# A change to a kernel

A Trainium2 kernel in raw Bass. Each change is traced through the code before it is run; then its result is given, and at the end why.

## The inputs

From the reference program:

~~~python
D_MODEL = 2048
BATCH = 1
SEQ = 512
DEPTH = 1
HEAD_DIM = 128
GDN_HEADS = 8
GDN_WIDTH = GDN_HEADS * HEAD_DIM
GDN_CONV = 4
GDN_CHUNK = 64
MOBA_HEADS = 8
MOBA_WIDTH = MOBA_HEADS * HEAD_DIM
MOBA_BLOCK = 256
MOBA_TOPK = 3
MOBA_QCHUNK = 32
ROPE_THETA = 10000.0
EPS = 1e-6
N_BRANCH = 2
SPLIT_SIZES = [3 * GDN_WIDTH, GDN_WIDTH, GDN_HEADS, GDN_HEADS,
               3 * MOBA_WIDTH, MOBA_WIDTH, N_BRANCH * D_MODEL]
SPLIT_POINTS = [int(s) for s in np.cumsum(SPLIT_SIZES)[:-1]]
IN_COLS = int(sum(SPLIT_SIZES))
kernel_name = "hybrid_gdn_moba_gated_merge"
_drawn_inputs = setup_inputs
def setup_inputs(seed: int = 0) -> dict:
    key = jax.random.key(seed)
    ks = jax.random.split(key, 14)
    f32 = jnp.float32
    x = jax.random.normal(ks[0], (BATCH, SEQ, D_MODEL), f32)
    norm_w = 1.0 + 0.02 * jax.random.normal(ks[1], (DEPTH, D_MODEL), f32)
    w_in = jax.random.normal(ks[2], (DEPTH, D_MODEL, IN_COLS), f32) * D_MODEL ** -0.5
    gdn_conv_w = jax.random.normal(ks[3], (DEPTH, GDN_CONV, 3 * GDN_WIDTH), f32) * GDN_CONV ** -0.5
    gdn_a_log = jnp.log(jax.random.uniform(ks[4], (DEPTH, GDN_HEADS), f32, 1.0, 16.0))
    dt = jnp.exp(jax.random.uniform(ks[5], (DEPTH, GDN_HEADS), f32, np.log(1e-3), np.log(1e-1)))
    gdn_dt_bias = dt + jnp.log(-jnp.expm1(-dt))
    gdn_norm_w = 1.0 + 0.02 * jax.random.normal(ks[6], (DEPTH, HEAD_DIM), f32)
    moba_q_norm_w = 1.0 + 0.02 * jax.random.normal(ks[7], (DEPTH, HEAD_DIM), f32)
    moba_k_norm_w = 1.0 + 0.02 * jax.random.normal(ks[8], (DEPTH, HEAD_DIM), f32)
    w_out_gdn = jax.random.normal(ks[9], (DEPTH, GDN_WIDTH, D_MODEL), f32) * GDN_WIDTH ** -0.5
    w_out_moba = jax.random.normal(ks[10], (DEPTH, MOBA_WIDTH, D_MODEL), f32) * MOBA_WIDTH ** -0.5
    w_o = jax.random.normal(ks[11], (DEPTH, D_MODEL, D_MODEL), f32) * D_MODEL ** -0.5
    return {"x": x, "norm_w": norm_w, "w_in": w_in, "gdn_conv_w": gdn_conv_w,
            "gdn_a_log": gdn_a_log, "gdn_dt_bias": gdn_dt_bias, "gdn_norm_w": gdn_norm_w,
            "moba_q_norm_w": moba_q_norm_w, "moba_k_norm_w": moba_k_norm_w,
            "w_out_gdn": w_out_gdn, "w_out_moba": w_out_moba, "w_o": w_o}
def setup_inputs(seed=0):
    import zlib
    import numpy as np
    out = dict(_drawn_inputs(seed))
    spreads = {}
    factors = {'norm_w': 5.157, 'gdn_norm_w': 8.0, 'moba_q_norm_w': 8.0, 'moba_k_norm_w': 8.0}
    for name, (base, spread) in spreads.items():
        noise = np.random.default_rng([zlib.crc32(name.encode()), seed]).standard_normal(out[name].shape)
        drawn = base * np.exp(spread * noise) if base else spread * noise
        out[name] = __import__('jax').numpy.asarray(drawn.astype(out[name].dtype))
    for name, factor in factors.items():
        out[name] = (out[name] * factor).astype(out[name].dtype)
    return out
~~~

## The kernel

This version passes the check below. Parts that the changes do not touch are left out, as marked.

~~~python
from contextlib import ExitStack
import numpy as np
import concourse.bass as bass
from concourse import mybir
F32 = mybir.dt.float32
F32R = mybir.dt.float32r
ALU = mybir.AluOpType
ACT = mybir.ActivationFunctionType
AX_X = mybir.AxisListType.X
P = 128
D = 2048
T = 512
NT = T // P
KT = D // P
H = 8
W = H * P
EPS = 1e-6
# ... lines 18 to 24 left out
SCALE = float(P) ** -0.5
LNSCALE = float(np.log(SCALE))
STRIPES = (("gk", COL_GDN + W), ("gq", COL_GDN), ("gv", COL_GDN + 2 * W), ("gz", COL_GDN + 3 * W),
# ... lines 28 to 36 left out
(C_ID, C_TRIU, C_DMASK, C_CMASK, C_STRICT, C_M16, C_L32, C_L64) = range(8)
NCONST = 8
(HC_G, HC_CG, HC_B, HC_NB, HC_NBE, HC_KD, HC_GL) = range(7)
NHC = 7
R_CONV, R_GW, R_QW, R_KW = 0, 96, 97, 98
# ... lines 42 to 56 stand in the diff
 p3_done resid x3_loaded out_stored
""".split()
def hybrid_layer(nc, x, norm_w, w_in, gdn_conv_w, gdn_a_log, gdn_dt_bias, gdn_norm_w, moba_q_norm_w,
                 moba_k_norm_w, w_out_gdn, w_out_moba, w_o, consts, rope, out):
    xs = x[0]
# ... lines 62 to 68 left out
    ctx = ExitStack()
    with ctx:
        def sb(name, shape, dt=F32, at=ctx):
            return at.enter_context(nc.sbuf_tensor(name, shape, dt))
        s = {n: ctx.enter_context(nc.semaphore(n)) for n in SEMS}
        bank = [ctx.enter_context(nc.psum_tensor(f"bank{i}", [P, 512], F32)) for i in range(8)]
        PJ = bank[0:2]
        G0, G1, G2 = bank[2:5]
        A0, A1, A2 = bank[5:8]
        h_hi = sb("h_hi", [P, KT, T], F32R)
        h_lo = sb("h_lo", [P, KT, T], F32R)
# ... lines 80 to 87 stand in the diff
        lnscale = sb("lnscale", [P, 1])
        sg = sb("sg", [P, 2, 2, T])
        mgt = sb("mgt", [P, 2, T])
        baT = sg[:4 * H, 0, 0, :]
        ab = mgt[:, 1, P:P + NT * 2 * H].rearrange("p (t c) -> p t c", t=NT)
# ... lines 93 to 95 left out
        area = ExitStack()
        tmp = ExitStack()
        w16 = sb("w16", [P, KT, 2 * H], at=tmp)
        w16s = sb("w16_split", [P, KT, 2, 2 * H], F32R, at=tmp)
        rows = sb("rows", [P, P], at=tmp)
        xt = sb("x_tiles", [P, NT, D], at=tmp)
# ... lines 102 to 115 stand in the diff
        qkT = sb("qkT", [P, T], at=area)
        st = [sb(f"state{i}", [P, P], at=area) for i in range(2)]
        zA = sb("zA", [P, T], at=area)
        hcol = sb("hcol", [P, NHC, NT], at=area)
# ... lines 120 to 126 stand in the diff
        qr = sb("q_rope", [P, T], at=area)
        vT = sb("vT", [P, T], at=area)
        stat = sb("softmax_stats", [P, 4, NT], at=area)
        cst = sb("cst", [P, NCONST, P], at=area)
        area.close()
        late = ExitStack()
        act_raw = sb("act_raw", [P, 2, D], at=ctx)
        o_split = sb("o_split", [P, OCH, 2, 4, T], F32R, at=late)
        late.close()
        x3 = sb("x_residual", [P, NT, 512], at=ctx)
        y3 = sb("out_tiles", [P, NT, 512], at=ctx)
        def o_hi(o):
            return o_split[:, o // 4, 0, o % 4, :]
        def o_lo(o):
# ... lines 141 to 143 left out
        Eg, L2, Yt = w2_, w2_, w2_
        dTs, L4 = w0_, w0_
        Up, U2, XTt = w1_, w1_, w1_
        Ud, U4, vn = w3_, w3_, w3_
        Ld, L8, o1 = w4_, w4_, w4_
        Ln = lm[0]
        probs = [bv, pr1]
        dest = {"gk": rawc["gk"][:, 4:], "gq": rawc["gq"][:, 4:], "gv": rawc["gv"][:, 4:], "gz": zA[:],
                "bk": pt[:, 0, :], "bq": pt[:, 1, :], "bv": bv[:], "bz": zB[:]}
# ... lines 153 to 166 left out
        def _(sp):
# ... lines 168 to 175 left out
            sp.dma_start(w16[:], w_in3[:, :, COL_BETA:COL_BETA + 2 * H]).then_inc(s["w16_loaded"], 16)
# ... lines 177 to 180 left out
            def load(n, slot, src):
                sp.dma_start(raw[slot][:].rearrange("p (k c) -> p k c", k=src.shape[1]), src)\
# ... lines 183 to 192 left out
            for row, src in ((R_CONV, gdn_conv_w[0].rearrange("j (c p) -> (j c) p", p=P)),
                             (R_GW, gdn_norm_w), (R_QW, moba_q_norm_w), (R_KW, moba_k_norm_w)):
                sp.dma_start(rows[row:row + src.shape[0], :], src).then_inc(s["rows_loaded"], 16)
# ... lines 196 to 199 left out
            sp.wait_ge(s["x_T"], 4 * NT)
# ... lines 201 to 231 left out
                    if kc == 1:
                        sp.wait_ge(s["win_done"], N3)
                        sp.wait_ge(s["resid"], eb * NT + (NT + 1))
                        sp.dma_start(x3[:], xs.rearrange("(t p) d -> p t d", p=P)[:, :, bass.ds(eb * 512, 512)])\
                            .then_inc(s["x3_loaded"], 16)
# ... lines 237 to 243 stand in the diff
                part = xt[:, t, X_SPLIT:]
                pool.wait_ge(s["x_rstd"], t + 1)
                pool.tensor_scalar(part, part, rsx[:, t:t + 1], None, ALU.mult).then_inc(s["x_rs"], 1)
                pool.wait_ge(s["x_rs"], t + 1)
                pool.tensor_tensor(part, part, nw[:, X_SPLIT:], ALU.mult).then_inc(s["x_scaled_b"], 1)
            pool.wait_ge(s["ba_mm"], 1)
            for k in ("gk", "gq", "gv"):
                pool.memset(rawc[k][:, 0:4], 0.0).then_inc(s["pads"], 1)
            def head(h, p):
# ... lines 253 to 264 left out
                for c, r in ((0, kr), (1, qr)):
                    pool.wait_ge(s["b_n"], 2 * h + c + 1)
                    pool.wait_ge(s["s_mm"], 4 * h)
                    pool.tensor_tensor(r[:], pt[:, c, :], cos, ALU.mult).then_inc(s["b_cos"], 1)
                pool.wait_ge(s["o_2"], h + 1)
                pool.dma_start(o_dram[bass.ds(h, 1)].rearrange("o p t -> p (o t)"), o1[:]).then_inc(s["o_out"], 16)
# ... lines 271 to 280 left out
            pool.wait_ge(s["o_out"], 16 * H)
# ... lines 282 to 306 left out
        def _(pe):
# ... lines 308 to 333 left out
            def four(ps, lhsT, rhs):
                for t in range(NT):
                    mm = pe.matmul(ps[:, tile4(t)], lhsT[:, tile4(t)], rhs[:, tile4(t)], start=True, stop=True)
                return mm
            def turn(ps, src):
                for t in range(NT):
                    mm = pe.transpose(ps[:, tile4(t)], src[:, tile4(t)], ident)
                return mm
            def cgrow(h):
                pe.wait_ge(s["hcol"], h + 1)
                pe.wait_ge(s["st"], 3 * h)
                for t in range(NT):
# ... lines 346 to 356 stand in the diff
            def kk(h):
                pe.wait_ge(s["cg_eg"], h + 1)
                four(G2, cv["gk"], cv["gk"]).then_inc(s["kk_mm"], 1)
            def qk(h):
                pe.wait_ge(s["norm"], 2 * h + 2)
                four(G1, cv["gk"], cv["gq"]).then_inc(s["qk_mm"], 1)
            def UT(h):
                pe.wait_ge(s["kkd"], h + 1)
                pe.wait_ge(s["kdec"], h + 1)
                turn(G0, Up).then_inc(s["UT_mm"], 1)
# ... lines 367 to 369 left out
            def n1(h):
# ... lines 371 to 373 left out
                four(G0, Ud, Ld)
                four(G1, Ld, Ud).then_inc(s["n1_mm"], 1)
            def n2(h):
# ... lines 377 to 379 left out
                four(G0, U2, L2)
                four(G1, L2, U2)
                four(G2, L2, xa).then_inc(s["n2_mm"], 1)
            def n3(h):
# ... lines 384 to 386 left out
                four(G0, U4, L4)
# ... lines 388 to 392 left out
            def vTs(h):
                pe.wait_ge(s["silu"], 3 * h + 3)
                pe.wait_ge(s["U4"], h + 1)
                turn(G1, cv["gv"]).then_inc(s["vT_mm"], 1)
            def ma(h, k):
                src = (xb, xa, xb)[k]
                if k == 0:
                    pe.wait_ge(s["X8"], h + 1)
                    pe.wait_ge(s["L8"], h + 1)
                    pe.wait_ge(s["vb"], h + 1)
                elif k == 1:
                    pe.wait_ge(s["X"], 3 * h + k)
                if k < 2:
                    pe.wait_ge((s["L32m"], s["L64m"])[k], h + 1)
                    four(G0, lm[k + 1], src)
                    mm = turn(G1, src)
                else:
                    for t in range(NT):
                        a, b = tile4h(t)
                        pe.matmul(G0[:P // 2, b], Ln[P // 2:, a], src[P // 2:, b], start=True, stop=True)
                    for t in range(NT):
                        a, b = tile4h(t)
                        mm = pe.transpose(G1[:P // 2, a], src[:P // 2, a], ident[:P // 2, :P // 2])
# ... lines 416 to 426 left out
            def kS(h, t):
                pe.wait_ge(s["st"], 3 * h + t)
                pe.matmul(G1[:, :P], cv["gk"][:, tile4(t)], st[(t - 1) % 2][:], start=True, stop=True)\
                    .then_inc(s["ks_mm"], 1)
            def vnew(h, t):
                if t == 0:
                    pe.wait_ge(s["vb"], h + 1)
                    pe.wait_ge(s["X"], 3 * h + 3)
                else:
                    pe.wait_ge(s["vbk"], 3 * h + t)
                pe.matmul(G1[:, :P], xb[:, tile4(t)], vb[:, tile4(t)], start=True, stop=True).then_inc(s["vn_mm"], 1)
            def outs_(h, t):
                pe.wait_ge(s["vn"], 4 * h + t + 1)
                if t < NT - 1:
                    pe.wait_ge(s["kdec"], h + 1)
                    pe.matmul(G2[:, :P], kdec[:, tile4(t)], vn[:, tile4(t)], start=True, stop=True)\
                        .then_inc(s["st_mm"], 1)
                if t == 0:
                    pe.wait_ge(s["qkd"], h + 1)
                    pe.wait_ge(s["qdec"], h + 1)
                else:
                    pe.matmul(G0[:, tile4(t)], st[(t - 1) % 2][:], qdec[:, tile4(t)], start=True, stop=False)
# ... lines 449 to 461 stand in the diff
                turn(A2, bv).then_inc(s["bvT_mm"], 1)
            def scores(h, t):
                pe.wait_ge(s["b_rope"], 2 * h + 2)
                if t >= 2:
# ... lines 466 to 469 left out
            def pTs(h, t):
                pe.wait_ge(s["s_norm"], 4 * h + t + 1)
                if t == 0:
                    pe.wait_ge(s["bvT"], h + 1)
                else:
                    pe.wait_ge(s["pT"], 4 * h + t)
                for k in range(t + 1):
                    mm = pe.transpose(A2[:, tile4(k)], probs[t % 2][:, tile4(k)], ident)
                mm.then_inc(s["pT_mm"], 1)
            def pv(h):
                pe.wait_ge(s["pT"], 4 * h + 4)
                for k in range(NT):
                    mm = pe.matmul(A0[:, k * P:], vT[:, tile4(k)], pt[:, k, k * P:],
                                   start=(k == 0), stop=(k == NT - 1))
                mm.then_inc(s["pv_mm"], 1)
            def head(h, p):
                def win(w, a, b):
                    window(h * NW + w, w % 2, a, b)
# ... lines 488 to 506 left out
                else:
                    beta_alpha_T()
                    win(1, 0, 7)
                    cumulate()
# ... lines 511 to 524 stand in the diff
                qk(h)
                win(3, 1, 4)
                n1(h)
                win(3, 4, 7)
                n2(h)
# ... lines 530 to 556 left out
                b_ss(h, 0)
# ... lines 558 to 561 left out
                win(5, 11, 14)
                outs_(h, 1)
                win(5, 14, 16)
                kS(h, 2)
                win(6, 0, 2)
# ... lines 567 to 582 stand in the diff
                tok = slice(half * T // 2, (half + 1) * T // 2)
                for k in range(KT):
                    wk = w16s[:, k, :, :].rearrange("p b c -> p (b c)")
                    pe.matmul(A1[:4 * H, tok], wk, h_hi[:, k, tok], start=(k == 0), stop=False)
                    mm = pe.matmul(A1[:4 * H, tok], wk, h_lo[:, k, tok], start=False, stop=(k == KT - 1))
                return mm
            def beta_alpha_T():
                pe.wait_ge(s["ba_copied"], 1)
                for t in range(NT):
                    mm = pe.transpose(A0[:, t * 4 * H:(t + 1) * 4 * H], baT[:, tile4(t)], ident[:4 * H, :4 * H])
                mm.then_inc(s["ba_T"], 1)
            def cumulate():
                pe.wait_ge(s["consts"], 16)
# ... lines 596 to 602 stand in the diff
                for q in range(4):
                    g = 4 * t + q
                    if q in (0, 3):
                        pe.wait_ge((s["x_scaled_a"], s["x_scaled_b"])[q // 3], t + 1)
                    if g >= 4:
                        pe.wait_ge(s["x_lo"], g - 3)
                    for k in range(4):
                        mm = pe.transpose(xbank[q][:, tile4(k)], xt[:, t, (4 * q + k) * P:(4 * q + k + 1) * P], ident)
                    mm.then_inc(s["x_T"], 1)
# ... lines 612 to 615 left out
            pe.transpose(A2[:, :P], rows[:], ident).then_inc(s["rows_T"], 1)
            pe.wait_ge(s["w16_lo"], 1)
            pe.wait_ge(s["x_lo"], 8)
# ... lines 619 to 622 left out
            pe.wait_ge(s["x_lo"], 16)
            beta_alpha(1).then_inc(s["ba_mm"], 1)
# ... lines 625 to 655 left out
            ybank = ((G0, G1), (A0, A1))
            def y(n, slot, u):
                pe.wait_ge(s["lo_ready"], n + 1)
                for b in range(2):
                    pe.wait_ge(s["act_lo"], 2 * b + 2)
                    ps = ybank[u][b]
                    for k in range(H):
                        c = slice((b * H + k) * P, (b * H + k + 1) * P)
                        o = b * H + k
                        pe.matmul(ps[:], w_hi[slot][:, c], o_hi(o), start=(k == 0), stop=False)
                        pe.matmul(ps[:], w_hi[slot][:, c], o_lo(o), start=False, stop=False)
                        mm = pe.matmul(ps[:], w_lo[slot][:, c], o_hi(o), start=False, stop=(k == H - 1))
# ... lines 668 to 704 left out
        def _(act):
            loaded = (s["raw_loaded0"], s["raw_loaded1"])
            act.preload_act_table_set("natural_log_exp_and_others")
            def split(n, slot, at, halves=None):
# ... lines 709 to 713 left out
                act.activation(w_hi[slot][:], raw[slot][:], ACT.Copy).then_inc(s["hi_ready"], 1)
            def sigmoid(ap, sem, n):
                act.activation(ap, ap, ACT.Exp, scale=-1.0).then_inc(sem, 1)
# ... lines 717 to 719 left out
                act.activation(ap, ap, ACT.Exp, scale=-1.0).then_inc(sem, 1)
            def evac(h, w):
                name = STRIPES[w][0]
                act.wait_ge(s["win_done"], h * NW + w + 1)
                if not (isinstance(h, int) and h == 0):
                    if name in ("gk", "gq"):
                        act.wait_ge(s["norm"], 2 * h + w - 1)
                    elif name == "gv":
                        act.wait_ge(s["silu"], 3 * h)
                    elif name == "gz":
                        act.wait_ge(s["o_2"], h)
                    elif name == "bk":
                        act.wait_ge(s["pv_mm"], h)
                    elif name == "bv":
                        act.wait_ge(s["pT_mm"], 4 * h)
                act.activation(dest[name], PJ[w % 2][:], ACT.Copy).then_inc(s["win_evac"], 1)
# ... lines 736 to 739 left out
                act.activation(dT[:], dT[:], ACT.Exp).then_inc(s["cg_dt"], 1)
            def silu(h, c):
                act.wait_ge(s["clampd"], 3 * h + c + 1)
                sigmoid(rawc[("gk", "gq", "gv")[c]][:, 4:], s["sig"], 9 * h + 3 * c)
            def sq(h, c):
# ... lines 745 to 750 stand in the diff
                act.activation(r, (G0, G1)[c][:], ACT.Ln, bias=eps[:, 0:1]).then_inc(s["rn_ln"], 1)
                act.wait_ge(s["rn_ln"], 2 * h + c + 1)
                if c == 0:
                    act.activation(r, r, ACT.Exp, scale=-0.5).then_inc(s["rn"], 1)
                else:
                    act.activation(r, r, ACT.Exp, scale=-0.5, bias=lnscale[:, 0:1]).then_inc(s["rn"], 1)
            def n1(h):
                act.wait_ge(s["n1_mm"], h + 1)
                act.wait_ge(s["qdec"], h + 1)
                act.activation(L2[:], G0[:], ACT.Copy).then_inc(s["L2"], 1)
            def n2(h):
                act.wait_ge(s["n2_mm"], h + 1)
                act.activation(L4[:], G0[:], ACT.Copy).then_inc(s["L4"], 1)
                act.activation(U4[:], G1[:], ACT.Copy).then_inc(s["U4"], 1)
            def n3(h):
                act.wait_ge(s["n3_mm"], h + 1)
                act.activation(L8[:], G0[:], ACT.Copy).then_inc(s["L8"], 1)
            def ma(h, k):
                act.wait_ge(s["ma_mm"], 3 * h + k + 1)
                if k < 2:
                    act.activation(Yt[:], G0[:], ACT.Copy).then_inc(s["Y"], 1)
                else:
                    act.activation(corner(Yt, 1), corner(G0, 1), ACT.Copy).then_inc(s["Y"], 1)
            def vnew(h, t):
                act.wait_ge(s["vn_mm"], 4 * h + t + 1)
                act.activation(vn[:, tile4(t)], G1[:, :P], ACT.Copy).then_inc(s["vn"], 1)
# ... lines 777 to 782 stand in the diff
                act.wait_ge(s["o_ln"], h + 1)
                act.activation(onorm[:], onorm[:], ACT.Exp, scale=-0.5).then_inc(s["o_rn"], 1)
            def zsig(h, b):
                act.wait_ge(s["zclamp"], 2 * h + b + 1)
                sigmoid(zt[:], s["zsig"], 6 * h + 3 * b)
            def b_sq(h, c):
                act.wait_ge(s["win_evac"], NW * h + 5 + c)
                if c == 0:
                    act.wait_ge(s["pv_mm"], h)
# ... lines 792 to 797 stand in the diff
                act.wait_ge(s["b_ln"], 2 * h + c + 1)
                act.activation(pt[:, 2, :], pt[:, 2, :], ACT.Exp, scale=-0.5).then_inc(s["b_rn"], 1)
            def softmax(h, t):
                act.wait_ge(s["s_nmax"], 4 * h + t + 1)
                if t >= 2:
                    act.wait_ge(s["pT_mm"], 4 * h + t - 1)
                elif t == 0:
                    act.wait_ge(s["bvT_mm"], h + 1)
                n = (t + 1) * P
                act.activation(probs[t % 2][:, :n], (A0, A1)[t % 2][:, :n], ACT.Exp, scale=SCALE,
                               bias=stat[:, 1, t:t + 1], accum_out=stat[:, 2, t:t + 1]).then_inc(s["s_exp"], 1)
            def pTc(h, t):
                act.wait_ge(s["pT_mm"], 4 * h + t + 1)
                act.activation(pt[:, 0:t + 1, tile4(t)],
                               A2[:, :(t + 1) * P].rearrange("p (k c) -> p k c", c=P), ACT.Copy).then_inc(s["pT"], 1)
# ... lines 813 to 819 left out
            def head(h, p):
                if p is not None:
                    evac(p, NW - 1)
                    split_next(h, 0)
                    cgrow(h)
                if p is not None:
# ... lines 826 to 832 left out
                    evac(h, 0)
# ... lines 834 to 836 left out
                    silu(h, 0)
                    sq(h, 0)
                else:
                    evac(h, 0)
                    decay_steps()
                    split_next(h, 1)
                    silu(h, 0)
# ... lines 844 to 846 left out
                evac(h, 1)
                split_next(h, 2)
                rnorm(h, 0)
                silu(h, 1)
                sq(h, 1)
                rnorm(h, 1)
                evac(h, 2)
# ... lines 854 to 856 left out
                silu(h, 2)
                n3(h)
                evac(h, 3)
                split_next(h, 4)
                ma(h, 0)
                zsig(h, 0)
                ma(h, 1)
                ma(h, 2)
                evac(h, 4)
# ... lines 866 to 886 stand in the diff
                    act.wait_ge(s["x_sq"], t)
                act.activation(xsq[:], xt[:, t, :], ACT.Square, accum_out=ssx[:, t:t + 1]).then_inc(s["x_sq"], 1)
                act.wait_ge(s["x_sq"], t + 1)
                act.activation(rsx[:, t:t + 1], ssx[:, t:t + 1], ACT.Ln, scale=1.0 / D, bias=eps[:, 0:1])\
                    .then_inc(s["x_ln"], 1)
                act.wait_ge(s["x_ln"], t + 1)
                act.activation(rsx[:, t:t + 1], rsx[:, t:t + 1], ACT.Exp, scale=-0.5).then_inc(s["x_rstd"], 1)
            def x_hi(t):
                for q in range(4):
                    act.wait_ge(s["x_T"], 4 * t + q + 1)
                    act.activation(h_hi[:, 4 * q:4 * q + 4, tile4(t)], q4((G0, G1, G2, A0)[q]), ACT.Copy)\
                        .then_inc(s["x_hi"], 1)
            x_rstd(0)
            x_rstd(1)
            x_hi(0)
            x_rstd(2)
            x_hi(1)
            act.wait_ge(s["w16_loaded"], 16)
            act.activation(w16s[:, :, 0, :], w16[:], ACT.Copy).then_inc(s["w16_hi"], 1)
            x_rstd(3)
            x_hi(2)
            split(0, 0, 1)
            x_hi(3)
            split(1, 1, 1)
            def decay_steps():
                act.wait_ge(s["ba_step"], 2)
                sigmoid(ba[:, 0], s["ba_step"], 2)
                act.wait_ge(s["ba_step"], 5)
                act.activation(ba[:, 2], ba[:, 1], ACT.Abs).then_inc(s["ba_step"], 1)
                act.wait_ge(s["ba_step"], 6)
                act.activation(ba[:, 2], ba[:, 2], ACT.Exp, scale=-1.0).then_inc(s["ba_step"], 1)
                act.wait_ge(s["ba_step"], 7)
                act.activation(ba[:, 2], ba[:, 2], ACT.Ln, bias=1.0).then_inc(s["ba_step"], 1)
                act.activation(alog, alog, ACT.Exp).then_inc(s["ba_step"], 1)
            def decay_exps():
                act.wait_ge(s["ba_step"], BA_G + 3)
                act.activation(ba[:, 3], ba[:, 3], ACT.Exp).then_inc(s["ba_step"], 1)
                act.activation(ba[:, 4], ba[:, 1], ACT.Exp).then_inc(s["ba_step"], 1)
                act.activation(ba[:, 2], ba[:, 2], ACT.Exp).then_inc(s["ba_step"], 1)
            act.wait_ge(s["ba_mm"], 1)
            act.activation(baT, A1[:4 * H, :], ACT.Copy).then_inc(s["ba_copied"], 1)
# ... lines 928 to 932 left out
            evac(last, NW - 1)
# ... lines 934 to 944 left out
            def act_split(c, dst, count=4):
                act.wait_ge((s["act_loaded0"], s["act_loaded1"])[c % 2], 16 * (c // 2 + 1))
                act.activation(dst.rearrange("p k t -> p (k t)"), act_raw[:, c % 2, :count * T],
                               ACT.Copy).then_inc(s["act_hi"], 1)
# ... lines 949 to 975 left out
            def last_hi(u):
                act.wait_ge(s["mg"], KT - 1 + u)
                act.activation(h_hi[:, KT - 2 + u, :], mgt[:, u, :], ACT.Copy).then_inc(s["last_hi"], 1)
# ... lines 979 to 992 left out
        def _(dve):
            def split(n, slot):
                dve.wait_ge(s["hi_ready"], n + 1)
                dve.tensor_tensor(w_lo[slot][:], raw[slot][:], w_hi[slot][:].bitcast(F32), ALU.subtract)\
# ... lines 997 to 1000 left out
            def cgrow(h):
                dve.wait_ge(s["cgrow_mm"], h + 1)
                dve.wait_ge(s["cg_dts"], h)
                for t in range(NT):
                    dve.scalar_tensor_tensor(dT[:, tile4(t)], G2[:, tile4(t)], hcol[:, HC_CG, t:t + 1],
                                             cst[:, C_DMASK, :], ALU.subtract, ALU.add).then_inc(s["cg_arg"], 1)
            def conv(h, c):
                name, col = (("gk", H), ("gq", 0), ("gv", 2 * H))[c]
                r, y = rawc[name], cv[name]
                dve.wait_ge(s["win_evac"], h * NW + c + 1)
                dve.wait_ge((s["ks_mm"], s["qk_mm"], s["vT_mm"])[c], (3 * h, h, h)[c])
# ... lines 1012 to 1014 left out
                dve.tensor_scalar(y[:], r[:, 4:4 + T], tap(3), None, ALU.mult).then_inc(s["conv"], 1)
                for j in range(3):
                    dve.wait_ge(s["conv"], n + j + 1)
                    dve.scalar_tensor_tensor(y[:], r[:, 1 + j:1 + j + T], tap(j), y[:], ALU.mult, ALU.add)\
                        .then_inc(s["conv"], 1)
                dve.wait_ge(s["conv"], n + 4)
                dve.tensor_scalar(r[:, 4:], y[:], LEAST, None, ALU.max).then_inc(s["clampd"], 1)
            def silu(h, c):
# ... lines 1023 to 1028 stand in the diff
                dve.tensor_tensor(cv[name][:], cv[name][:], rawc[name][:, 4:], ALU.mult).then_inc(s["norm"], 1)
            def kT(h):
                dve.wait_ge(s["kT_mm"], h + 1)
                dve.wait_ge(s["st_mm"], 3 * h)
                dve.tensor_tensor(q4(kdec), q4(G0), hcb(HC_KD), ALU.mult).then_inc(s["kdec"], 1)
# ... lines 1034 to 1038 left out
            def UT(h):
                dve.wait_ge(s["UT_mm"], h + 1)
                dve.wait_ge(s["ma_mm"], 3 * h)
                dve.tensor_tensor(q4(Ln), q4(G0), hcb(HC_NB), ALU.mult).then_inc(s["Ln"], 1)
            def LT(h):
                dve.wait_ge(s["LT_mm"], h + 1)
                dve.wait_ge(s["o_mm"], 4 * h)
                dve.tensor_tensor(q4(Ud), q4(G2), over(cst[:, C_M16, :]), ALU.mult).then_inc(s["Ud"], 1)
                dve.wait_ge(s["o_out"], 16 * h)
# ... lines 1048 to 1050 left out
            def qk(h):
                dve.wait_ge(s["cg_dt"], h + 1)
                dve.wait_ge(s["qk_mm"], h + 1)
                dve.tensor_tensor(qkT[:], G1[:], dT[:], ALU.mult).then_inc(s["qkd"], 1)
                dve.wait_ge(s["cg_eg"], h + 1)
                dve.wait_ge(s["norm"], 2 * h + 2)
                dve.tensor_tensor(qdec[:], cv["gq"][:], Eg[:], ALU.mult).then_inc(s["qdec"], 1)
            def n1(h):
                dve.wait_ge(s["n1_mm"], h + 1)
                dve.tensor_copy(U2[:], G1[:]).then_inc(s["U2"], 1)
            def n2(h):
                dve.wait_ge(s["n2_mm"], h + 1)
                dve.wait_ge(s["X1"], h + 1)
                dve.wait_ge(s["vn_mm"], 4 * h)
# ... lines 1065 to 1073 left out
            def vTs(h):
                dve.wait_ge(s["vT_mm"], h + 1)
                dve.tensor_tensor(q4(vb), q4(G1), hcb(HC_B), ALU.mult).then_inc(s["vb"], 1)
            def ma(h, k):
                dve.wait_ge(s["ma_mm"], 3 * h + k + 1)
                if k < 2:
                    dve.tensor_copy(XTt[:], G1[:]).then_inc(s["XT"], 1)
                else:
                    dve.tensor_copy(corner(XTt, 0), corner(G1, 0)).then_inc(s["XT"], 1)
# ... lines 1083 to 1091 left out
            def kS(h, t):
                dve.wait_ge(s["ks_mm"], 3 * h + t)
                dve.wait_ge(s["vb"], h + 1)
                dve.scalar_tensor_tensor(vb[:, tile4(t)], G1[:, :P], hcol[:, HC_NBE, t:t + 1], vb[:, tile4(t)],
                                         ALU.mult, ALU.add).then_inc(s["vbk"], 1)
            def state(h, t):
                dve.wait_ge(s["st_mm"], 3 * h + t + 1)
                if t == 0:
                    dve.tensor_copy(st[0][:], G2[:, :P]).then_inc(s["st"], 1)
                else:
# ... lines 1102 to 1107 stand in the diff
                    .then_inc(s["o_1"], 1)
                dve.wait_ge(s["o_1"], h + 1)
                dve.wait_ge(s["zs"], 2 * h + 1)
                dve.tensor_tensor(o1[:], o1[:], zA[:], ALU.mult).then_inc(s["o_2"], 1)
            def zclamp(h, b):
                dve.wait_ge(s["win_evac"], h * NW + (4, 8)[b])
                dve.tensor_scalar(zt[:], (zA, zB)[b][:], LEAST, None, ALU.max).then_inc(s["zclamp"], 1)
            def zmul(h, b):
# ... lines 1116 to 1121 stand in the diff
                lo, hi = slice(0, P // 2), slice(P // 2, P)
                dve.wait_ge(s["b_rn"], 2 * h + c + 1)
                dve.scalar_tensor_tensor(x_, x_, chan[:, w:w + 1], pt[:, 2, :], ALU.mult, ALU.mult)\
                    .then_inc(s["b_n"], 1)
                dve.wait_ge(s["b_n"], 2 * h + c + 1)
# ... lines 1127 to 1129 left out
                dve.tensor_tensor(pt[lo, 3, :], pt[hi, c, :], cossin[hi, 1, :], ALU.mult).then_inc(s["b_sinlo"], 1)
                dve.tensor_tensor(pt[hi, 3, :], pt[lo, c, :], cossin[lo, 1, :], ALU.mult).then_inc(s["b_sinhi"], 1)
                dve.wait_ge(s["b_sinlo"], 2 * h + c + 1)
                dve.wait_ge(s["b_sinhi"], 2 * h + c + 1)
                dve.wait_ge(s["b_cos"], 2 * h + c + 1)
                dve.tensor_tensor(r[:], r[:], pt[:, 3, :], ALU.add).then_inc(s["b_rope"], 1)
            def bvTs(h):
                dve.wait_ge(s["bvT_mm"], h + 1)
                dve.wait_ge(s["pv_mm"], h)
                dve.tensor_copy(vT[:], A2[:]).then_inc(s["bvT"], 1)
            def softmax_max(h, t):
                ps = (A0, A1)[t % 2]
                dve.wait_ge(s["s_mm"], 4 * h + t + 1)
                dve.tensor_tensor(ps[:, tile4(t)], ps[:, tile4(t)], cst[:, C_CMASK, :], ALU.add)\
                    .then_inc(s["s_mask"], 1)
                dve.wait_ge(s["s_mask"], 4 * h + t + 1)
                dve.tensor_reduce(stat[:, 0, t:t + 1], ps[:, :(t + 1) * P], AX_X, ALU.max).then_inc(s["s_max"], 1)
# ... lines 1147 to 1159 left out
            def head(h, p):
                n = h * NW
                if p is None:
                    decays()
                    dve.wait_ge(s["pads"], 3)
                    conv(h, 0)
# ... lines 1166 to 1171 stand in the diff
                else:
                    columns(h)
                    split(n + 1, 1)
                    cgrow(h)
                    softmax_max(p, 0)
# ... lines 1177 to 1181 left out
                    softmax_norm(p, 1)
                    softmax_max(p, 3)
                    softmax_norm(p, 2)
                    softmax_norm(p, 3)
                    conv(h, 0)
# ... lines 1187 to 1198 stand in the diff
                qk(h)
                split(n + 4, 0)
                n1(h)
                conv(h, 2)
                n2(h)
                silu(h, 2)
# ... lines 1205 to 1209 left out
                split(n + 5, 1)
                zmul(h, 0)
                mb(h, 0)
                ma(h, 1)
                mb(h, 1)
# ... lines 1215 to 1220 stand in the diff
                state(h, 1)
# ... lines 1222 to 1229 stand in the diff
            dve.sem_inc(s["resid"], NT + 1)
            dve.wait_ge(s["nw_loaded"], 16)
            def x_scale(t):
                dve.wait_ge(s["x_rstd"], t + 1)
                dve.scalar_tensor_tensor(xt[:, t, :X_SPLIT], xt[:, t, :X_SPLIT], rsx[:, t:t + 1],
                                         nw[:, :X_SPLIT], ALU.mult, ALU.mult).then_inc(s["x_scaled_a"], 1)
            def x_lo(t):
                for q in range(4):
                    dve.wait_ge(s["x_hi"], 4 * t + q + 1)
                    dve.tensor_tensor(h_lo[:, 4 * q:4 * q + 4, tile4(t)], q4((G0, G1, G2, A0)[q]),
                                      h_hi[:, 4 * q:4 * q + 4, tile4(t)].bitcast(F32), ALU.subtract)\
                        .then_inc(s["x_lo"], 1)
            x_scale(0)
            x_scale(1)
            x_lo(0)
            x_scale(2)
            x_lo(1)
            dve.wait_ge(s["w16_hi"], 1)
            dve.tensor_tensor(w16s[:, :, 1, :], w16[:], w16s[:, :, 0, :].bitcast(F32), ALU.subtract).then_inc(s["w16_lo"], 1)
            x_scale(3)
            x_lo(2)
            dve.wait_ge(s["rows_T"], 1)
            dve.tensor_copy(chan[:], A2[:, :P]).then_inc(s["rows_ready"], 1)
            split(0, 0)
            x_lo(3)
            split(1, 1)
            dve.wait_ge(s["rows_ready"], 1)
            def decays():
                dve.wait_ge(s["ba_T"], 1)
                dve.wait_ge(s["ab_loaded"], 32)
                parts = A0[:, :NT * 4 * H].rearrange("p (t b c) -> p t b c", t=NT, b=2)
                dve.tensor_copy(ab, parts[:, :, 0, :]).then_inc(s["ab_sum"], 1)
                dve.wait_ge(s["ab_sum"], 1)
                dve.tensor_tensor(ab, ab, parts[:, :, 1, :], ALU.add).then_inc(s["ab_sum"], 1)
                dve.wait_ge(s["ab_sum"], 2)
                dve.tensor_scalar(ba[:, 0], ab[:, :, 0:H], LEAST, None, ALU.max).then_inc(s["ba_step"], 1)
                dve.tensor_tensor(ba[:, 1], ab[:, :, H:2 * H], dtb.unsqueeze(1).broadcast_to([P, NT, H]), ALU.add)\
                    .then_inc(s["ba_step"], 1)
                dve.wait_ge(s["ba_step"], 9)
                dve.scalar_tensor_tensor(ba[:, 3], ba[:, 1], 0.0, ba[:, 2], ALU.max, ALU.add)\
                    .then_inc(s["ba_step"], 1)
                dve.wait_ge(s["ba_step"], 10)
                dve.scalar_tensor_tensor(ba[:, 5], ba[:, 3], -1.0, alog.unsqueeze(1).broadcast_to([P, NT, H]),
                                         ALU.mult, ALU.mult).then_inc(s["ba_step"], 1)
            def cumulated():
                dve.wait_ge(s["cg_mm"], 1)
                cg = A2[:, :NT * H].rearrange("p (t h) -> p t h", t=NT)
                gl = A2[:, NT * H:2 * NT * H].rearrange("p (t h) -> p t h", t=NT)
                dve.tensor_copy(ba[:, 1], cg).then_inc(s["ba_step"], 1)
                dve.tensor_copy(ba[:, 2], gl).then_inc(s["ba_step"], 1)
                dve.wait_ge(s["ba_step"], 13)
                dve.tensor_tensor(ba[:, 3], ba[:, 2], ba[:, 1], ALU.subtract).then_inc(s["ba_step"], 1)
            def head_columns():
                dve.wait_ge(s["ba_step"], 17)
                dve.tensor_tensor(ba[:, 4], ba[:, 4], ba[:, 0], ALU.mult).then_inc(s["ba_step"], 1)
                dve.wait_ge(s["ba_step"], 18)
                for kind, b in ((HC_G, 5), (HC_CG, 1), (HC_B, 0), (HC_KD, 3), (HC_GL, 2)):
                    dve.tensor_copy(hc[:, :, kind, :], ba[:, b].rearrange("p t h -> p h t")).then_inc(s["hc_set"], 1)
                for kind, b in ((HC_NB, 0), (HC_NBE, 4)):
                    dve.tensor_scalar(hc[:, :, kind, :], ba[:, b].rearrange("p t h -> p h t"), -1.0, None, ALU.mult)\
                        .then_inc(s["hc_set"], 1)
                dve.wait_ge(s["hc_set"], NHC)
# ... lines 1292 to 1297 left out
            def act_split(c, src, dst, count=4):
                dve.wait_ge(s["act_hi"], c + 1)
                dve.tensor_tensor(dst.rearrange("p k t -> p (k t)"), act_raw[:, c % 2, :count * T],
                                  src.rearrange("p k t -> p (k t)").bitcast(F32), ALU.subtract)\
                    .then_inc(s["act_lo"], 1)
            def merge(n, u, j):
                dve.wait_ge(s["win_done"], n + 1)
                dve.wait_ge(s["g_sig"], 6 * j + 6)
                a, b = ((G0, G1), (A0, A1))[u]
# ... lines 1307 to 1348 left out
            def last_lo(u):
                dve.wait_ge(s["last_hi"], u + 1)
                dve.tensor_tensor(h_lo[:, KT - 2 + u, :], mgt[:, u, :], h_hi[:, KT - 2 + u, :].bitcast(F32),
                                  ALU.subtract).then_inc(s["last_lo"], 1)
# ... lines 1353 to 1395 left out
def kernel(**inputs):
# ... lines 1397 to 1403 left out
    for name, a in arrays.items():
        args.append(nc.dram_tensor(name, a.shape, mybir.dt.from_np(a.dtype), kind="ExternalInput").ap())
# ... lines 1406 to 1409 left out
~~~

## The check

Each version is built for the chip and then run in the instruction-level simulator with its race detector on. The run must end, and the outputs must be finite and agree with the reference within bounds. A version can fail by a data race, a semaphore race, a deadlock, NaN or inf, wrong values, a read of memory that it has not written, or a refusal by the build. The simulator fills memory that was never written with NaN and refuses most reads of bytes that still belong to an earlier tile. The race detector takes semaphore waits and drains, with what follows from them, as order. Queue order serves between TensorE's matmuls and transposes, except in the row-tile case below; on another engine it does not order a compute instruction's write after an earlier compute instruction's read, whatever the distance. It also counts as data races, when nothing orders them, two engines on one PSUM bank and 32-partition quadrant, reads included; two matmuls from different row tiles of one tiling mode into one bank and quadrant; and two Pool instructions in which different Q7 cores both read or both write the same 16 partitions, the cores being counted from each operand's start partition. A wait on an engine's compute instruction covers its earlier compute instructions. Most reads of SBUF or PSUM bytes last written under another tensor's name are refused, padding included.

## Change 1, to the kernel above

~~~diff
--- before.py
+++ after.py
@@ -42,15 +42,15 @@
 SEMS = """
  ident_loaded consts rope_loaded nw_loaded rows_loaded rows_set rows_T rows_ready ab_loaded
  x_loaded0 x_loaded1 x_loaded2 x_loaded3 x_sq x_ln x_rstd x_rs x_scaled_a x_scaled_b
- x_T x_hi x_lo w16_loaded w16_hi w16_lo ba_mm ba_copied ba_T ab_sum ba_step cg_mm hc_set ones_set pads
+ x_T x_hi x_lo w16_loaded w16_hi w16_lo ba_mm ba_copied ba_T ab_sum ba_step cg_mm hc_set ones_set ones_r pads
  raw_loaded0 raw_loaded1 y_loaded0 y_loaded1 hi_ready lo_ready win_done win_evac
  hcol cgrow_mm cg_arg cg_eg cg_dt cg_dts
- conv clampd sig silu sqd ss_mm rn_ln rn norm
+ conv clampd sig silu sqd sq_hi sq_lo ss_mm rn_ln rn norm
  kT_mm kdec kk_mm kkd qk_mm qkd qdec UT_mm Ln LT_mm Ud Ld X1 L32m L64m
  n1_mm L2 U2 n2_mm X2 L4 U4 n3_mm X4 L8 n4_mm X8 ma_mm Y XT mb_mm X
- vT_mm vb ks_mm vbk vn_mm vn st_mm st o_mm o_sq o_ss o_ln o_rn o_1 o_2 o_out
+ vT_mm vb ks_mm vbk vn_mm vn st_mm st o_mm o_sq o_hi o_lo o_ss o_ln o_rn o_1 o_2 o_out
  zclamp zsig zs
- b_sq b_ss b_ln b_rn b_n b_cos b_sinlo b_sinhi b_rope bvT_mm bvT
+ b_sq b_hi b_lo b_ss b_ln b_rn b_n b_cos b_sinlo b_sinhi b_rope bvT_mm bvT
  s_mm s_mask s_max s_nmax s_exp s_rec s_norm pT_mm pT pv_mm ob ob_out
  g_evac g_sig ya yb mg mg_out
  act_loaded0 act_loaded1 act_hi act_lo last_hi last_lo
@@ -80,8 +80,9 @@
         raw = [sb(f"w_raw{i}", [P, D]) for i in range(2)]
         w_hi = [sb(f"w_hi{i}", [P, D], F32R) for i in range(2)]
         w_lo = [sb(f"w_lo{i}", [P, D], F32R) for i in range(2)]
-        ones = sb("ones", [P, P])
-        mean = sb("mean", [P, P])
+        ones_f = sb("ones_f", [P, P])
+        ones = sb("ones", [P, P], F32R)
+        mean = sb("mean", [P, P], F32R)
         chan = sb("chan", [P, P])
         hc = sb("hc", [P, H, NHC, NT])
         eps = sb("eps", [P, 1])
@@ -102,14 +103,23 @@
         nw = sb("norm_w_rows", [P, D], at=tmp)
         xsq = sb("x_square", [P, D], at=tmp)
         tmp.close()
-        rawc = {k: sb(f"raw_{k}", [P, T + 4], at=area) for k in ("gk", "gq", "gv")}
+        def sb_both(name, shape):
+            rounded = ExitStack()
+            r = sb(name + "_r", shape, F32R, at=rounded)
+            rounded.close()
+            return sb(name, shape, at=area), r
+        rawc, rawc_r = {}, {}
+        for k in ("gk", "gq", "gv"):
+            rawc[k], rawc_r[k] = sb_both(f"raw_{k}", [P, T + 4])
         cv = {k: sb(f"conv_{k}", [P, T], at=area) for k in ("gk", "gq", "gv")}
         dT = sb("decayT", [P, T], at=area)
-        w0_, w1_, w2_, w3_, w4_ = [sb(f"work{i}", [P, T], at=area) for i in range(5)]
+        w0_ = sb("work0", [P, T], at=area)
+        w1_, w1_r = sb_both("work1", [P, T])
+        w2_, w3_, w4_ = [sb(f"work{i}", [P, T], at=area) for i in range(2, 5)]
         xa = sb("inv_a", [P, T], at=area)
         xb = sb("inv_b", [P, T], at=area)
         lm = [sb(f"lower{i}", [P, T], at=area) for i in range(3)]
-        onorm = sb("out_norm", [P, T], at=area)
+        onorm, onorm_r = sb_both("out_norm", [P, T])
         kdec = sb("k_decay", [P, T], at=area)
         vb = sb("v_beta", [P, T], at=area)
         qdec = sb("q_decay", [P, T], at=area)
@@ -120,7 +130,7 @@
         cossin = sb("cossin", [P, 2, T], at=area)
         zB = sb("zB", [P, T], at=area)
         zt = sb("z_tmp", [P, T], at=area)
-        pt = sb("pt", [P, 4, T], at=area)
+        pt, pt_r = sb_both("pt", [P, 4, T])
         bv = sb("bv", [P, T], at=area)
         pr1 = sb("probs1", [P, T], at=area)
         kr = sb("k_rope", [P, T], at=area)
@@ -237,7 +247,7 @@
         @block.gpsimd
         def _(pool):
             pool.memset(rows[:], 0.0).then_inc(s["rows_set"], 1)
-            for tile, value in ((ones, 1.0), (mean, 1.0 / P), (eps, EPS), (lnscale, LNSCALE)):
+            for tile, value in ((ones_f, 1.0), (eps, EPS), (lnscale, LNSCALE)):
                 pool.memset(tile[:], value).then_inc(s["ones_set"], 1)
             pool.wait_ge(s["nw_loaded"], 16)
             for t in range(NT):
@@ -346,11 +356,13 @@
                     mm = pe.matmul(G2[:, tile4(t)], hcol[:, HC_G, t:t + 1].broadcast_to([P, P]), triu,
                                    start=True, stop=True)
                 mm.then_inc(s["cgrow_mm"], 1)
+            def channel_sum(ps, factor, hi, lo):
+                pe.matmul(ps[:], factor[:], hi, start=True, stop=False)
+                return pe.matmul(ps[:], factor[:], lo, start=False, stop=True)
             def ss(h, c):
-                pe.wait_ge(s["sqd"], 2 * h + c + 1)
+                pe.wait_ge(s["sq_lo"], 2 * h + c + 1)
                 pe.wait_ge((s["o_1"], s["o_ln"])[c], h)
-                pe.matmul((G0, G1)[c][:], ones[:], rawc[("gk", "gq")[c]][:, 4:], start=True, stop=True)\
-                    .then_inc(s["ss_mm"], 1)
+                channel_sum((G0, G1)[c], ones, onorm_r[:], rawc_r[("gk", "gq")[c]][:, 4:]).then_inc(s["ss_mm"], 1)
             def kT(h):
                 pe.wait_ge(s["norm"], 2 * h + 1)
                 turn(G0, cv["gk"]).then_inc(s["kT_mm"], 1)
@@ -449,13 +461,13 @@
                 pe.matmul(G0[:, tile4(t)], vn[:, tile4(t)], qkT[:, tile4(t)], start=(t == 0), stop=True)\
                     .then_inc(s["o_mm"], 1)
             def gnorm(h):
-                pe.wait_ge(s["o_sq"], h + 1)
-                pe.matmul(G1[:], mean[:], onorm[:], start=True, stop=True).then_inc(s["o_ss"], 1)
+                pe.wait_ge(s["o_lo"], h + 1)
+                channel_sum(G1, mean, w1_r[:], onorm_r[:]).then_inc(s["o_ss"], 1)
             def b_ss(h, c):
-                pe.wait_ge(s["b_sq"], 2 * h + c + 1)
+                pe.wait_ge(s["b_lo"], 2 * h + c + 1)
                 if c == 0:
                     pe.wait_ge(s["pT"], 4 * h)
-                pe.matmul(A2[:], mean[:], pt[:, 2, :], start=True, stop=True).then_inc(s["b_ss"], 1)
+                channel_sum(A2, mean, pt_r[:, 3, :], pt_r[:, 2, :]).then_inc(s["b_ss"], 1)
             def bvTs(h):
                 pe.wait_ge(s["win_evac"], NW * h + 7)
                 pe.wait_ge(s["b_ln"], 2 * h + 2)
@@ -511,14 +523,16 @@
                     win(1, 7, 14)
                     cgrow(h)
                     win(1, 14, 16)
+                win(2, 0, 3)
                 ss(h, 0)
-                win(2, 0, 6)
+                win(2, 3, 9)
                 kT(h)
                 kk(h)
-                win(2, 6, 11)
+                win(2, 9, 12)
+                UT(h)
+                win(2, 12, 14)
                 ss(h, 1)
-                UT(h)
-                win(2, 11, 15)
+                win(2, 14, 15)
                 LT(h)
                 win(2, 15, 16)
                 win(3, 0, 1)
@@ -567,16 +581,17 @@
                 vnew(h, 2)
                 win(6, 2, 4)
                 outs_(h, 2)
-                b_ss(h, 1)
                 win(6, 4, 7)
                 kS(h, 3)
+                b_ss(h, 1)
                 win(6, 7, 10)
                 vnew(h, 3)
                 win(6, 10, 13)
                 outs_(h, 3)
                 win(6, 13, 16)
+                win(7, 0, 1)
                 gnorm(h)
-                win(7, 0, 4)
+                win(7, 1, 4)
                 bvTs(h)
                 win(7, 4, 16)
             def beta_alpha(half):
@@ -596,7 +611,7 @@
                 pe.wait_ge(s["ba_step"], BA_G)
                 g = mgt[:, 0, 5 * NT * H:6 * NT * H]
                 pe.matmul(A2[:, :NT * H], triu, g, start=True, stop=True)
-                pe.matmul(A2[:, NT * H:2 * NT * H], ones[:], g, start=True, stop=True).then_inc(s["cg_mm"], 1)
+                pe.matmul(A2[:, NT * H:2 * NT * H], ones_f[:], g, start=True, stop=True).then_inc(s["cg_mm"], 1)
             pe.wait_ge(s["ident_loaded"], 16)
             xbank = (G0, G1, G2, A0)
             def x_turn(t):
@@ -745,6 +760,12 @@
                 k = ("gk", "gq")[c]
                 act.wait_ge(s["silu"], 3 * h + c + 1)
                 act.activation(rawc[k][:, 4:], cv[k][:], ACT.Square).then_inc(s["sqd"], 1)
+                if c == 0:
+                    act.wait_ge(s["o_1"], h)
+                else:
+                    act.wait_ge(s["ss_mm"], 2 * h + 1)
+                act.wait_ge(s["sqd"], 2 * h + c + 1)
+                act.activation(onorm_r[:], rawc[k][:, 4:], ACT.Copy).then_inc(s["sq_hi"], 1)
             def rnorm(h, c):
                 r = rawc[("gk", "gq")[c]][:, 4:]
                 act.wait_ge(s["ss_mm"], 2 * h + c + 1)
@@ -777,6 +798,8 @@
             def gnorm_sq(h):
                 act.wait_ge(s["o_mm"], 4 * h + 4)
                 act.activation(onorm[:], G0[:], ACT.Square).then_inc(s["o_sq"], 1)
+                act.wait_ge(s["o_sq"], h + 1)
+                act.activation(w1_r[:], onorm[:], ACT.Copy).then_inc(s["o_hi"], 1)
             def gnorm(h):
                 act.wait_ge(s["o_ss"], h + 1)
                 act.activation(onorm[:], G1[:], ACT.Ln, bias=eps[:, 0:1]).then_inc(s["o_ln"], 1)
@@ -792,6 +815,11 @@
                 else:
                     act.wait_ge(s["b_n"], 2 * h + 1)
                 act.activation(pt[:, 2, :], pt[:, c, :], ACT.Square).then_inc(s["b_sq"], 1)
+            def b_hi(h, c):
+                act.wait_ge(s["b_sq"], 2 * h + c + 1)
+                if c == 1:
+                    act.wait_ge(s["b_rope"], 2 * h + 1)
+                act.activation(pt_r[:, 3, :], pt[:, 2, :], ACT.Copy).then_inc(s["b_hi"], 1)
             def b_rn(h, c):
                 act.wait_ge(s["b_ss"], 2 * h + c + 1)
                 act.activation(pt[:, 2, :], A2[:], ACT.Ln, bias=eps[:, 0:1]).then_inc(s["b_ln"], 1)
@@ -866,21 +894,25 @@
                 split_next(h, 5)
                 b_sq(h, 0)
                 vnew(h, 0)
+                b_hi(h, 0)
                 b_rn(h, 0)
                 vnew(h, 1)
                 evac(h, 5)
                 vnew(h, 2)
                 split_next(h, 6)
                 b_sq(h, 1)
+                b_hi(h, 1)
                 b_rn(h, 1)
                 vnew(h, 3)
                 if p is not None:
                     act.wait_ge(s["ob_out"], 16 * h)
                 gnorm_sq(h)
+                evac(h, 6)
                 gnorm(h)
-                evac(h, 6)
                 split_next(h, 7)
-            act.wait_ge(s["ones_set"], 4)
+            act.wait_ge(s["ones_set"], 3)
+            act.activation(ones[:], ones_f[:], ACT.Copy).then_inc(s["ones_r"], 1)
+            act.activation(mean[:], ones_f[:], ACT.Copy, scale=1.0 / P).then_inc(s["ones_r"], 1)
             def x_rstd(t):
                 act.wait_ge((s["x_loaded0"], s["x_loaded1"], s["x_loaded2"], s["x_loaded3"])[t], 16)
                 if t > 0:
@@ -1023,6 +1055,10 @@
                 name = ("gk", "gq", "gv")[c]
                 dve.wait_ge(s["sig"], 9 * h + 3 * c + 3)
                 dve.tensor_tensor(cv[name][:], cv[name][:], rawc[name][:, 4:], ALU.mult).then_inc(s["silu"], 1)
+            def sq_lo(h, c):
+                k = ("gk", "gq")[c]
+                dve.wait_ge(s["sq_hi"], 2 * h + c + 1)
+                dve.tensor_tensor(rawc_r[k][:, 4:], rawc[k][:, 4:], onorm[:], ALU.subtract).then_inc(s["sq_lo"], 1)
             def norm(h, c):
                 name = ("gk", "gq")[c]
                 dve.wait_ge(s["rn"], 2 * h + c + 1)
@@ -1102,6 +1138,9 @@
                     dve.wait_ge(s["st"], 3 * h + t)
                     dve.scalar_tensor_tensor(st[t % 2][:], st[(t - 1) % 2][:], hcol[:, HC_GL, t:t + 1], G2[:, :P],
                                              ALU.mult, ALU.add).then_inc(s["st"], 1)
+            def o_lo_(h):
+                dve.wait_ge(s["o_hi"], h + 1)
+                dve.tensor_tensor(onorm_r[:], onorm[:], w1_[:], ALU.subtract).then_inc(s["o_lo"], 1)
             def gnorm(h):
                 dve.wait_ge(s["o_rn"], h + 1)
                 dve.scalar_tensor_tensor(o1[:], G0[:], chan[:, R_GW:R_GW + 1], onorm[:], ALU.mult, ALU.mult)\
@@ -1116,6 +1155,10 @@
                 z = (zA, zB)[b]
                 dve.wait_ge(s["zsig"], 6 * h + 3 * b + 3)
                 dve.tensor_tensor(z[:], z[:], zt[:], ALU.mult).then_inc(s["zs"], 1)
+            def b_lo(h, c):
+                dve.wait_ge(s["b_hi"], 2 * h + c + 1)
+                dve.tensor_tensor(pt_r[:, 2, :], pt[:, 2, :], pt[:, 3, :], ALU.subtract)\
+                    .then_inc(s["b_lo"], 1)
             def b_norm(h, c):
                 r, w = ((kr, R_KW), (qr, R_QW))[c]
                 x_ = pt[:, c, :]
@@ -1166,6 +1209,7 @@
                     cumulated()
                     silu(h, 0)
                     head_columns()
+                    sq_lo(h, 0)
                     columns(h)
                     cgrow(h)
                     split(n + 2, 0)
@@ -1187,12 +1231,14 @@
                     split(n + 2, 0)
                     silu(h, 0)
                     attn_out(p)
+                    sq_lo(h, 0)
                 conv(h, 1)
                 norm(h, 0)
                 split(n + 3, 1)
                 kT(h)
                 silu(h, 1)
                 kk(h)
+                sq_lo(h, 1)
                 UT(h)
                 norm(h, 1)
                 LT(h)
@@ -1215,6 +1261,7 @@
                 ma(h, 2)
                 mb(h, 2)
                 split(n + 6, 0)
+                b_lo(h, 0)
                 state(h, 0)
                 kS(h, 1)
                 b_norm(h, 0)
@@ -1222,8 +1269,10 @@
                 kS(h, 2)
                 state(h, 2)
                 split(n + 7, 1)
+                b_lo(h, 1)
                 kS(h, 3)
                 b_norm(h, 1)
+                o_lo_(h)
                 gnorm(h)
                 split(n + 8, 0)
                 bvTs(h)
~~~

### Trace

1. Diff in order.
 - SEMS adds ones_r, sq_hi, sq_lo, o_hi, o_lo, b_hi and b_lo.
 - ones_f is fp32 [P,P]; ones and mean become F32R.
 - `sb_both` makes two handles per buffer: `name + "_r"` in F32R, released at once, then `name` in F32. It serves raw_gk/gq/gv, work1, out_norm and pt.
 - Pool fills ones_f, eps and lnscale, so ones_set reaches 3.
 - PE gets `channel_sum`, two accumulating F32R matmuls into G0/G1 (ss), G1 (gnorm) and A2 (b_ss).
 - PE order moves: ss(0) inside window 2, UT before ss(1), b_ss(h,1) after kS(h,3), gnorm after win(7,0,1).
 - cumulate reads ones_f.
 - ACT adds high-part copies into onorm_r, w1_r and pt_r[:,3], moves evac(h,6) before gnorm, and builds ones and mean.
 - DVE adds sq_lo, o_lo_ and b_lo, and places them in head.

2. Constants. ones_set counts three memsets and ACT waits for 3, so the count agrees. ACT then writes ones and mean as F32R. PE has no printed wait on ones_r; does anything order these writes? ss waits sq_lo, which follows sq_hi, an ACT compute instruction issued later than both copies, and a wait on an engine's compute instruction covers its earlier compute instructions. gnorm and b_ss wait o_lo and b_lo, likewise downstream of ACT. The value is 1/128, exact in any rounded format. cumulate reads ones_f in fp32 beside fp32 g. Its visibility runs from the Pool memsets through ACT's ones_set wait to ba_step, which ACT increments later. Closed by `act.wait_ge(s["ones_set"], 3)`.

3. Operand rules for `channel_sum`. Both operands are F32R, as in the existing h_hi and w16s matmuls. One bank of 512 fp32 is written, with start=True and then start=False. The Trainium skill's PSUM page says the first matmul clears the bits and the second then adds. No other group opens in that bank between the two adjacent calls. Sound.

4. Storage of `sb_both`. `rounded.close()` frees the F32R tensor, then `sb(name, shape, at=area)` takes equal bytes from the same point. raw_gk is 516*4 = 2064 bytes under both names, so the pair appears meant to coincide. The sums require it: sq_lo subtracts `onorm[:]`, yet the only write of that rounded part is to `onorm_r[:]`. The two handles have different names, "out_norm_r" and "out_norm".

5. Head 0, ss path, who writes and who reads. ACT sq(0,0) does `act.activation(rawc[k][:, 4:], cv[k][:], ACT.Square)` into raw_gk, then `act.wait_ge(s["o_1"], h)` with h = 0, which passes. It waits sqd ≥ 1 and runs `act.activation(onorm_r[:], rawc[k][:, 4:], ACT.Copy)`, raising sq_hi to 1. Those 2048 bytes per partition are now last written under "out_norm_r". DVE sq_lo(0,0) waits sq_hi ≥ 1 and runs `dve.tensor_tensor(rawc_r[k][:, 4:], rawc[k][:, 4:], onorm[:], ALU.subtract)`. Its second input is read through "out_norm". Has anything written out_norm under that name? The first such write in head 0 is `act.activation(onorm[:], G0[:], ACT.Square)` in gnorm_sq, after o_mm reaches 4, much later. So this read meets bytes last written under another tensor's name, which the check refuses.

6. Could the read be covered some other way? Elsewhere the kernel reads a rounded tensor through the same handle, `h_hi[...].bitcast(F32)` and `w_hi[slot][:].bitcast(F32)`, which keeps the name. sq_lo does not use that form. If instead the two handles did not share bytes, out_norm would be unwritten at this read, holding an earlier tile's bytes or NaN. Either way the read is of memory not validly written under its name.

7. The other new reads. o_lo_ reads `w1_[:]` after `act.activation(w1_r[:], onorm[:], ACT.Copy)`: written as work1_r, read as work1. b_lo reads `pt[:, 3, :]` after `pt_r[:, 3, :]` is written: same pattern. The PE reads agree in name: `rawc_r[...]` is written by DVE as raw_gk_r, onorm_r by ACT in ss, pt_r[:,2] by b_lo. rnorm then writes `r` under raw_gk before norm reads it. These hold.

8. Ordering of ss for c = 1. Does ACT overwrite onorm_r while PE or DVE still reads it? `act.wait_ge(s["ss_mm"], 2 * h + 1)` waits for PE's first sum, and PE itself waited sq_lo, so the DVE read is done too. On later heads c = 0 waits o_1 ≥ h, the increment of the DVE instruction that reads onorm. For h = 3, o_1 ≥ 3 covers heads 0 to 2. No race appears.

9. Deadlock. PE issues kT, kk, UT, ss(1). UT needs kkd and kdec; DVE runs kT, silu(1), kk, sq_lo(1), UT. The DVE kk precedes sq_lo(1), so PE can pass UT. sq_lo(1) needs sq_hi = 2, and ACT reaches that after rnorm(0), silu(1) and ss_mm ≥ 1, already given. ss(0) needs sq_lo(0), which in head 0 follows head_columns; cumulate and PE's earlier windows precede it. No cycle in the printed lines.

10. Tail. gnorm_sq writes w1_r once o_mm = 4; earlier PE reads of work1 precede the last o_mm on PE's queue. gnorm on PE waits o_lo before reading w1_r and onorm_r. b_hi for c = 1 waits b_rope ≥ 2h+1, which covers the DVE read of pt[:,3]; for c = 0 the preceding b_sq waits pv_mm on later heads. These hold as far as printed.

11. Early use of onorm in head 0. By bytes, tmp starts w16 1024, w16s 2048, rows 512, xt 32768; area reaches out_norm at about 34864, over the end of xt and the start of nw. sq_hi follows silu on DVE, which comes after every x_scale and, through x_T, the Pool scaling. No collision shown.

12. Weighing. The build has no evident refusal, and no race or cycle shows first. The refusal at step 5 occurs on every schedule in head 0, at the first sq_lo, before o_lo_ or b_lo is reached. The forecast is an invalid read of another tensor's bytes.

Verdict before the run: it reads memory that it has not written, or goes out of bounds (chance of passing: 6 in 100).

### Result

The version read memory that it had not written, or went out of bounds.

~~~text
RuntimeError: Attempt to read data for sbuf tensor out_norm (id: 51) accessed memory that's potentially conflicting with
  - out_norm_r (line 72, 
~~~

## Trying a fix

Step 5 already found this fault: the message's `out_norm` (id 51) is its `onorm[:]` read in `sq_lo`, and `out_norm_r`, created at line 72 inside `sb`, is the name ACT wrote; the message is cut there. Step 7's reads of `w1_[:]` and `pt[:, 3, :]` repeat the slip. Each needs the writer's handle, bitcast to F32.

~~~diff
--- before.py
+++ after.py
@@ -1059,5 +1059,6 @@
                 k = ("gk", "gq")[c]
                 dve.wait_ge(s["sq_hi"], 2 * h + c + 1)
-                dve.tensor_tensor(rawc_r[k][:, 4:], rawc[k][:, 4:], onorm[:], ALU.subtract).then_inc(s["sq_lo"], 1)
+                dve.tensor_tensor(rawc_r[k][:, 4:], rawc[k][:, 4:], onorm_r[:].bitcast(F32), ALU.subtract)\
+                    .then_inc(s["sq_lo"], 1)
             def norm(h, c):
                 name = ("gk", "gq")[c]
@@ -1141,5 +1142,5 @@
             def o_lo_(h):
                 dve.wait_ge(s["o_hi"], h + 1)
-                dve.tensor_tensor(onorm_r[:], onorm[:], w1_[:], ALU.subtract).then_inc(s["o_lo"], 1)
+                dve.tensor_tensor(onorm_r[:], onorm[:], w1_r[:].bitcast(F32), ALU.subtract).then_inc(s["o_lo"], 1)
             def gnorm(h):
                 dve.wait_ge(s["o_rn"], h + 1)
@@ -1158,5 +1159,5 @@
             def b_lo(h, c):
                 dve.wait_ge(s["b_hi"], 2 * h + c + 1)
-                dve.tensor_tensor(pt_r[:, 2, :], pt[:, 2, :], pt[:, 3, :], ALU.subtract)\
+                dve.tensor_tensor(pt_r[:, 2, :], pt[:, 2, :], pt_r[:, 3, :].bitcast(F32), ALU.subtract)\
                     .then_inc(s["b_lo"], 1)
             def b_norm(h, c):
~~~

Each subtraction now reads the rounded part under the name that wrote it, while its first input was last written by the Square under the plain name. The Ln copies rewrite the residual bytes under the plain name before later reads. Bytes, counts and waits stay the same, so space is no new risk. What remains is a race or a cycle in left-out lines of the moved PE order that the early stop hid; none shows in the printed lines. Chance of passing: 84 in 100.

The patched version passed the check.

The run confirms that the three reads under the writer's names meet the check, and that no race or cycle in the left-out lines shows; the patched version was not run on a chip. The bytes, waits and instruction order are as before, so the patch only quiets the check and gives up nothing of the change. The hunks for `o_lo_` and `b_lo` were not tested alone. No printed place is left to mend.

## Why change 1 failed

The check's rule decides: most reads of bytes last written under another tensor's name are refused, and a DVE instruction's input is such a read here. Before the change each of these buffers had one handle, so writer and reader shared a name; `sb_both` brought the second.

Only the checker objects. `sb_both` frees the `_r` tensor and allocates an equal size next. Both are 4 bytes per element, the DVE wait orders the read, and the repaired read takes the same data. The repair therefore corrects the name for the check; the failing version on a chip was not run.

The trace in hindsight. Step 5 decided it, and it holds: it set the write in `sq` against the read in `sq_lo` and found no earlier write under the plain name. The sums recount: 516 × 4 = 2064, and counted from the start that tmp and area share, out_norm starts at about 34864, before xt ends at 36352.

Step 4 inferred that the two handles coincide; the message's conflict shows that they share bytes, and step 6's alternative of separate bytes falls away. Step 7 noted two more reads of the same pattern, in `o_lo_` and `b_lo`, and the patched version has neither. Its pass also bears out the absence of race and cycle in steps 8 to 10, which rested partly on left-out lines.

To carry over. When one buffer gets two tensor names over the same bytes, whatever their dtypes, match each read's handle with the handle of the last write, and use a bitcast of the writer's handle where the other dtype is wanted.
